# A change to a kernel

A Trainium2 kernel in raw Bass. Each change is traced through the code before it is run; then its result is given, and at the end why.

## The inputs

From the reference program:

~~~python
D_MODEL = 1024
BATCH = 1
SEQ = 256
DEPTH = 2
N_A_LAYERS = DEPTH // 2
N_B_LAYERS = DEPTH - N_A_LAYERS
EPS = 1e-6
PLE_DIM = 256
D_FF = ((8 * D_MODEL // 3 + 255) // 256) * 256
A_KEY_DIM = 128
A_HEADS = D_MODEL // A_KEY_DIM
A_VAL_DIM = D_MODEL // A_HEADS
A_WIDTH = A_HEADS * A_KEY_DIM
A_CHUNK = 64
B_HEADS = 16
B_NOPE = 128
B_ROPE = 64
B_VDIM = 128
B_Q_LORA = 512
B_KV_LORA = 256
Q_BLOCK = 128
ROPE_THETA = 10000.0
CHUNK = 64
NORM_EPS = 1e-6
SB_HEADS = 8
SB_HEAD_DIM = 64
SB_WIDTH = SB_HEADS * SB_HEAD_DIM
POOL_WINDOWS = (2, 4, 8, 16)
POOL_GROUPS = len(POOL_WINDOWS)
POOL_WIDTH = D_MODEL - SB_WIDTH
POOL_GROUP_DIM = POOL_WIDTH // POOL_GROUPS
EVEN_IN_WIDTH = 3 * SB_WIDTH + POOL_WIDTH
EVEN_MIX_WIDTH = SB_WIDTH + POOL_WIDTH
GLA_HEADS = 4
GLA_KEY_WIDTH = D_MODEL // 2
GLA_VALUE_WIDTH = D_MODEL
GLA_KEY_DIM = GLA_KEY_WIDTH // GLA_HEADS
GLA_VALUE_DIM = GLA_VALUE_WIDTH // GLA_HEADS
GLA_GATE_RANK = 16
GLA_TAU = 16.0
FFN_HIDDEN = 2816
CONV_WIDTH = 3
def setup_inputs(seed=0):
    out = dict(first_inputs(seed))
    for name, value in second_inputs(seed + 1).items():
        if name != "x":
            out[name + "_2"] = value
    return out
def setup_inputs(seed=0):
    import zlib
    import numpy as np
    out = dict(_drawn_inputs(seed))
    spreads = {}
    factors = {'a_out_gain': 3.8,
     'kv_norm_in': 8.0,
     'kv_latent_norm': 8.0,
     'b_q_norm': 8.0,
     'mix_norm_even_2': 3.008,
     'sb_q_gain_2': 8.0,
     'sb_k_gain_2': 8.0,
     'mix_norm_odd_2': 3.156,
     'gla_b_a_2': 8.0,
     'gla_o_gain_2': 6.632,
     'ffn_norm_2': 2.941,
     'ffn_conv_b_2': 5.959}
    for name, (base, spread) in spreads.items():
        noise = np.random.default_rng([zlib.crc32(name.encode()), seed]).standard_normal(out[name].shape)
        drawn = base * np.exp(spread * noise) if base else spread * noise
        out[name] = __import__('jax').numpy.asarray(drawn.astype(out[name].dtype))
    for name, factor in factors.items():
        out[name] = (out[name] * factor).astype(out[name].dtype)
    return out
~~~

## The kernel

This version passes the check below. Parts that the changes do not touch are left out, as marked.

~~~python
import numpy as np
from contextlib import ExitStack
import concourse.bass as bass
from concourse import mybir
F32 = mybir.dt.float32
F32R = mybir.dt.float32r
I32 = mybir.dt.int32
ALU = mybir.AluOpType
ACT = mybir.ActivationFunctionType
AX = mybir.AxisListType
P = 128
SEQ = 256
TB = SEQ // P
D = 1024
KD = D // P
# ... lines 16 to 18 left out
A_HEADS = 8
# ... lines 20 to 23 left out
GLA_HEADS = 4
# ... lines 25 to 34 left out
class Segment:
    def __init__(self, name, n, per, T, tiles):
        self.name, self.n, self.per, self.T, self.tiles = name, n, per, T, tiles
        self.base = None
    def unit(self, i, k=0):
        return i * self.per + (self.base + k)
    def cols(self, k):
        return min(self.T, len(self.tiles(0)) - k * self.T) * P
def segments(phases):
    segs = {}
    def add(name, n, per, T, tiles):
        segs[name] = Segment(name, n, per, T, tiles)
    def ffn(name, w_in, w_out):
# ... lines 48 to 52 left out
        add(name + ".first", 1, *opening, lambda i: up(0))
        add(name + ".loop", NJ - 1, 3, 16, lambda i: up(i + 1) + down(i))
        add(name + ".last", 1, 1, 16, lambda i: down(NJ - 1))
    def mixer(name, n, proj, out, first, loop, last, opening=None):
        add(name + ".proj0", 1, *first, lambda i: (opening or proj)(0))
        add(name + ".proj1", 1, *first, lambda i: proj(1))
# ... lines 59 to 67 stand in the diff
        t += [("kv_w_up", k, (2 * p + h) * 256 + 128) for k in range(2) for h in range(2)]
        t += [("b_w_uq", k, ((2 * p) * 192 + 128, (2 * p + 1) * 192 + 128)) for k in range(4)]
# ... lines 70 to 78 left out
    for ph in phases:
        kind, name = ph[0], ph[1]
# ... lines 81 to 88 stand in the diff
            add(name + ".gate", 1, 4, 16, lambda i, w=ph[2]: [(f"ple_w_gate.{w}", k, (2 * m + n) * P)
                                                              for m in range(4) for k in range(KD) for n in range(2)])
        elif kind == "kv":
            add(name, 1, 2, 12, lambda i: [("kv_w_down", k, c) for k in range(KD) for c in (0, P, (256, 256))])
        elif kind == "dq":
            add(name, 1, 3, 11, lambda i: [("b_w_dq", k, n * P) for k in range(KD) for n in range(4)])
        elif kind == "mla":
            mixer(name, B_PAIRS, mla_proj, lambda p: [("b_w_out", 2 * p + k, n * P) for k in range(2) for n in range(KD)],
                  (2, 10), (3, 12), (1, 16), lambda p: mla_proj(p)[8:16] + mla_proj(p)[:8] + mla_proj(p)[16:])
        elif kind == "even":
# ... lines 99 to 138 left out
def build(nc, weights, xT, pT, positions, params, pool_w, w_a2, consts, level_mask, out, phases=PHASES):
# ... lines 140 to 142 left out
    norm_index = {}
# ... lines 144 to 154 left out
    with ExitStack() as ctx:
        sems = {}
        def S(name):
            if name not in sems:
                sems[name] = ctx.enter_context(nc.semaphore(name))
            return sems[name]
        def sb(name, shape, dt=F32):
            return ctx.enter_context(nc.sbuf_tensor(name, shape, dt))
        def need(eng, name, value):
            if type(value) is int and value <= 0:
                return
            eng.wait_ge(S(name), value)
# ... lines 167 to 174 left out
        rstd = sb("rstd", [P, SEQ])
# ... lines 176 to 179 left out
        h_hi = sb("h_hi", [P, 2, SEQ], F32R)
        h_lo = sb("h_lo", [P, 2, SEQ], F32R)
        h_val = sb("h_val", [P, 2, SEQ])
# ... lines 183 to 201 left out
        acc = ctx.enter_context(nc.psum_tensor("acc", [P, 4, 512], F32))
        wk = ctx.enter_context(nc.psum_tensor("wk", [P, 4, 512], F32))
# ... lines 204 to 210 left out
        def param(name, col=0, n=1):
            c0 = PARAMS[name][0]
            if type(col) is int:
                return par[:, c0 + col:c0 + col + n]
            return par[:, bass.ds(col + c0, n)]
# ... lines 216 to 225 left out
        def round_unit(act, seg, i, k):
            slot, turn = stream_at(seg, i, k)
            act.wait_ge(S(f"raw_landed{slot}"), turn * 16 + 16)
            need(act, "unit_used", seg.unit(i, k) - SLOTS + 1)
            n = seg.cols(k)
            nc.scalar.activation(w_hi[slot][:, 0:n], raw[slot][:, 0:n], ACT.Copy).then_inc(S("hi_ready"), 1)
        def round_next(act, seg, i, k):
            if type(i) is int:
                u = seg.unit(i, k) + SLOTS
                if u < n_units:
                    round_unit(act, *order[u])
            elif k + SLOTS < seg.per:
                round_unit(act, seg, i, k + SLOTS)
            else:
                round_unit(act, seg, i + 1, k + SLOTS - seg.per)
        rests_on_dve = [ph[1] + ".loop" for ph in phases if ph[0] in ("ffn", "conv")]
        def dve_rest(v, seg, i, k):
            slot = stream_at(seg, i, k)[0]
            n = seg.cols(k)
            v.wait_ge(S("hi_ready"), seg.unit(i, k) + 1)
            nc.vector.tensor_tensor(w_lo[slot][:, 0:n], raw[slot][:, 0:n], w_hi[slot][:, 0:n].bitcast(F32),
                                    ALU.subtract).then_inc(S(f"lo_ready{slot}"), 1)
        def unit_done(eng, seg, i, k):
            eng.wait_ge(S("unit_used"), seg.unit(i, k) + 1)
        def use_tiles(pe, seg, i, first, handlers, signal=None, at_tile=None, wide=1):
            n_real = len(seg.tiles(0))
            for n, handler in enumerate(handlers):
                k, at = divmod(first + n * wide, seg.T)
                slot, turn = stream_at(seg, i, k)
                if at == 0:
                    pe.wait_ge(S(f"lo_ready{slot}"), turn + 1)
                assert at + wide <= seg.T
                cols = slice(at * P, (at + wide) * P)
                last = handler(w_hi[slot][:, cols], w_lo[slot][:, cols])
                at += wide - 1
                t = k * seg.T + at
                if at == seg.T - 1 or t == n_real - 1:
                    last.then_inc(S("unit_used"), 1)
                elif t == at_tile:
                    last.then_inc(S(signal), 1)
# ... lines 266 to 280 left out
        def out_tiles(n_k):
            return [channel_tile(acc[:, n // 2, n % 2 * SEQ:n % 2 * SEQ + SEQ], h_hi[:, k, :], h_lo[:, k, :])
                    for k in range(n_k) for n in range(KD)]
        def last_outputs(pe, seg, n_k):
            hs = out_tiles(n_k)
            for b in range(4):
                at = (n_k - 1) * KD + 2 * b
                use_tiles(pe, seg, 0, at, hs[at:at + 2], "acc_done" if b < 3 else None, at + 1)
# ... lines 289 to 293 left out
        def dve_add_acc(v, name, factor, last_seg):
            def update(b):
                if b < 3:
                    v.wait_ge(S("acc_done"), 3 * acc_index[name] + b + 1)
# ... lines 298 to 316 left out
        def act_x(act, name, k):
            x_ready(act, name, k // 2 + 1)
            act_free_xhi(act, name)
            nc.scalar.activation(x_of(name)[0][:, k, :], x[:, k, :], ACT.Copy, scale=scale_of(name, k)).then_inc(S("xg_hi"), 1)
        def dve_x(v, name, k):
            v.wait_ge(S("xg_hi"), xg_base[name] + k + 1)
            hi, lo = x_of(name)
            nc.vector.scalar_tensor_tensor(lo[:, k, :], x[:, k, :], scale_of(name, k), hi[:, k, :].bitcast(F32),
                                           ALU.mult, ALU.subtract).then_inc(S("xg_lo"), 1)
# ... lines 326 to 457 left out
        def pe_mean(pe, name):
# ... lines 459 to 469 left out
            last.then_inc(S("mean"), 1)
# ... lines 471 to 489 left out
        def pe_ffn(pe, name):
            first, loop, last = ffn_segs(name)
            n0 = ffn_index[name] * NJ
            xs_hi, xs_lo = x_of(name)
            def up(seg, i, j, opening=False):
                for half in range(2):
                    need(pe, "up_read", 2 * (n0 + j) - 1 + half)
                    hs = []
                    for k in range(KD):
                        for n in range(2):
                            bank = wk[:, half + 2 if opening and name in same_norm else half, :]
                            hs.append(channel_tile(bank[:, n * SEQ:n * SEQ + SEQ], xs_hi[:, k, :], xs_lo[:, k, :],
                                                   start=(k == 0 and n == 0)))
                    if opening and name in same_norm:
# ... lines 504 to 508 left out
                        else:
# ... lines 510 to 512 left out
                            pe.wait_ge(S("rstd_ready"), 2 * norm_index[name] + 2)
# ... lines 514 to 540 left out
        def act_ffn(act, name, conv):
            first, loop, last = ffn_segs(name)
            n0 = ffn_index[name] * NJ
            c0 = conv_index[name] * NJ if conv else 0
            def group(j):
                if conv:
                    for half in range(2):
# ... lines 548 to 550 left out
                        for n in range(2):
                            tile = j * 2 + (22 * half + n)
                            col = (tile + 44 * conv_index[name]) * 4
                            nc.scalar.activation(cv[half][:, n, :], src[:, n, 2:258], ACT.Identity, scale=param("conv", col + 2),
                                                 bias=param("conv", col + 3)).then_inc(S("conv_last"), 1)
# ... lines 556 to 562 left out
            def hidden(j, used, half_used=0):
# ... lines 564 to 568 left out
                nc.scalar.activation(h_hi[:, 0, :], h_val[:, 0, :], ACT.Copy).then_inc(S("h_hi_ready"), 1)
                need(act, "unit_used", used)
                nc.scalar.activation(h_hi[:, 1, :], h_val[:, 1, :], ACT.Copy).then_inc(S("h_hi_ready"), 1)
# ... lines 572 to 583 left out
            def body(j):
                round_next(act, loop, j, 0)
                round_next(act, loop, j, 1)
                group(j + 1)
                hidden(j + 1, loop.unit(j, 3), j + (ffn_index[name] * (NJ - 1) + 1))
                round_next(act, loop, j, 2)
# ... lines 590 to 592 left out
        def dve_ffn(v, name, conv):
            first, loop, last = ffn_segs(name)
# ... lines 595 to 597 left out
            def group(seg, i, j, ahead=()):
                bank = banks[2:4] if seg is first and name in same_norm else banks[0:2]
# ... lines 600 to 606 left out
                nc.vector.tensor_tensor(ff_gate[:, :, o:o + SEQ], bank[0], over_tokens(rstd[:, :], 2), ALU.mult).then_inc(S("up_read"), 1)
# ... lines 608 to 614 left out
                nc.vector.tensor_tensor(ff_up[:, :, o:o + SEQ], bank[1], over_tokens(rstd[:, :], 2), ALU.mult).then_inc(S("up_read"), 1)
# ... lines 616 to 619 left out
                if conv:
                    for half in range(2):
                        src = (ff_gate, ff_up)[half]
                        for n in range(2):
# ... lines 624 to 627 left out
                            nc.vector.scalar_tensor_tensor(cv[2 + half][:, n, :], src[:, n, 1:257], param("conv", col + 1),
                                                           cv[half][:, n, :], ALU.mult, ALU.add).then_inc(S("conv_one"), 1)
# ... lines 630 to 633 left out
                        for n in range(2):
                            col = (j * 2 + (22 * half + n) + 44 * conv_index[name]) * 4
                            v.wait_ge(S("conv_one"), 4 * (c0 + j) + 2 * half + n + 1)
                            nc.vector.scalar_tensor_tensor(cv[4 + half][:, n, :], src[:, n, 0:256], param("conv", col),
                                                           cv[2 + half][:, n, :], ALU.mult, ALU.add).then_inc(S("conv_two"), 1)
# ... lines 639 to 647 left out
                nc.vector.tensor_tensor(h_val[:, :, :], ff_act, cv[5] if conv else ff_up[:, :, 0:SEQ], ALU.mult).then_inc(S("h_ready"), 1)
                for k in range(2):
                    v.wait_ge(S("h_hi_ready"), 2 * (n0 + j) + (k + 1))
                    nc.vector.tensor_tensor(h_lo[:, k, :], h_val[:, k, :], h_hi[:, k, :].bitcast(F32), ALU.subtract).then_inc(S("h_lo_ready"), 1)
# ... lines 652 to 655 left out
            v.wait_ge(S("rstd_ready"), 2 * norm_index[name] + 2)
# ... lines 657 to 667 left out
        class Steps:
            def __init__(self, sem, *names):
                self.sem, self.names = sem, names
            def done(self, ins, name):
                assert name in self.names
                ins.then_inc(S(self.sem), 1)
            def after(self, eng, i, name):
                need(eng, self.sem, i * len(self.names) + (self.names.index(name) + 1))
        def scan(out_, decay, add, first=0.0):
            return nc.vector.tensor_tensor_scan(out_, decay, add, first, ALU.mult, ALU.add)
        def mul(out_, a, b):
            return nc.vector.tensor_tensor(out_, a, b, ALU.mult)
# ... lines 680 to 686 left out
        def tiles(ap, n):
            return ap.rearrange("p (n t) -> p n t", n=n)
        def mixer_segs(name):
            return [segs[f"{name}.{s}"] for s in ("proj0", "proj1", "loop", "out0", "out1")]
        def out_used(name, i):
            _, _, loop, out0, _ = mixer_segs(name)
            if type(i) is int:
                if i == 0:
                    return 0
                if i == loop.n + 1:
                    return out0.unit(0, 1)
            return loop.unit(i - 1, loop.per)
        def proj_place(name, i):
            proj0, proj1, loop, _, _ = mixer_segs(name)
            if type(i) is int and i < 2:
                return (proj0, proj1)[i], 0
            return loop, i - 2
# ... lines 704 to 707 left out
        def side_by_side(*hs):
            return [h for group in zip(*hs) for h in group]
        def x_tiles(dst, start, tokens=False):
            if tokens:
# ... lines 712 to 718 stand in the diff
        HG_P_O = Steps("hgrn_o", "o")
        HG_P_MEAN = Steps("hgrn_o_mean", "mean")
        HG_A_GATES = Steps("hgrn_sigmoids", "f", "minus_f", "log_f", "decays")
        HG_A_OUT_GATE = Steps("hgrn_gate_sigmoid", "sigmoid")
# ... lines 723 to 729 stand in the diff
        HG_A_0 = Steps("hgrn_act_setup", "e0", "e1")
        lb, one_lb = small[:, 0:8], small[:, 8:16]
        def halves(ap, m):
# ... lines 733 to 739 stand in the diff
                    b, n = divmod(slot, 2)
                    for blk in range(TB):
# ... lines 742 to 744 left out
                        last = nc.tensor.matmul(wk[:, 2 + b, c:c + P], keys, queries, start=(n == 0 and blk == 0), stop=True,
                                                skip_group_check=True)
                HG_P_SCORES.done(last, ("round_a", "round_b")[rnd])
            def mean(i):
                HG_A_SQUARE.after(pe, i, "square")
# ... lines 750 to 809 stand in the diff
                HG_P_MEAN.after(act, i, "mean")
                HG_A_OUT.done(nc.scalar.activation(hg_ln, wk[:, 3, 0:SEQ], ACT.Ln, bias=eps[:, :]), "ln")
                HG_A_OUT.after(act, i, "ln")
                HG_A_OUT.done(nc.scalar.activation(hg_rms, hg_ln, ACT.Exp, scale=-0.5), "rms")
            def sigmoids(i):
# ... lines 815 to 824 stand in the diff
                HG_A_GATES.done(nc.scalar.activation(hg_lf, hg_r[:, 0:SEQ], ACT.Ln, scale=one_lb[:, h], bias=lb[:, h]), "log_f")
            def decays(i):
                HG_V_PREP.after(act, i, "diff")
                HG_A_GATES.done(nc.scalar.activation(hg_ex, hg_diff, ACT.Exp), "decays")
# ... lines 829 to 849 stand in the diff
            HG_A_0.done(nc.scalar.activation(small[:, 16:24], small[:, 32:40], ACT.Exp), "e0")
            HG_A_0.done(nc.scalar.activation(small[:, 24:32], small[:, 40:48], ACT.Exp), "e1")
            round_next(act, proj0, 0, 1)
            act_rstd(act, "hgrn")
            sigmoids(0)
            HG_V_0.after(act, 0, "one_minus")
            log_f(0)
            round_next(act, proj0, 0, 2)
# ... lines 858 to 889 stand in the diff
            def prepare(i):
                HG_A_GATES.after(v, i, "minus_f")
# ... lines 892 to 904 left out
                HG_V_PREP.done(nc.vector.tensor_tensor(diff_k[:, 896:1024], hg_b[:, P - 1:P].to_broadcast([P, P]), hg_b[:, 0:P],
                                                       ALU.subtract), "diff")
            def scaled(i):
                HG_A_GATES.after(v, i, "decays")
                for level in range(LEVELS + 1):
                    m = 64 >> level if level < LEVELS else P
                    q_up, k_low = halves(hg_q, m)[1], halves(hg_k, m)[0]
                    qt_up, kt_low = halves(tiles(hg_qt, 8)[:, level, :], m)[1], halves(tiles(hg_kt, 8)[:, level, :], m)[0]
                    c = slice(level * P, level * P + P)
                    mul(qt_up, q_up, hg_ex[:, c].rearrange("p (n m) -> p n m", m=m))
# ... lines 915 to 926 stand in the diff
                    if n:
                        HG_V_GATHER.after(v, i, "ab"[rnd] + str(n - 1))
                    elif rnd:
# ... lines 930 to 932 left out
                    HG_V_GATHER.done(nc.vector.copy_predicated(blocks, mask8[:, level, :].unsqueeze(1).to_broadcast([P, 2, P]), data),
                                     "ab"[rnd] + str(n))
# ... lines 935 to 971 stand in the diff
            HG_V_0.done(nc.vector.reciprocal(small[:, 56:64], small[:, 48:56]), "recip")
            HG_V_0.after(v, 0, "recip")
            HG_V_0.done(mul(lb, small[:, 16:24], small[:, 56:64]), "lb")
            HG_V_0.after(v, 0, "lb")
            HG_V_0.done(nc.vector.tensor_scalar(one_lb, lb, -1.0, 1.0, ALU.mult, ALU.add), "one_minus")
            nc.vector.memset(small[:, 62:63], 0.0)
            nc.vector.memset(hg_qt, 0.0)
            nc.vector.memset(hg_kt, 0.0)
# ... lines 980 to 998 stand in the diff
            top = small[:, 48:56]
            HG_V_0.done(nc.vector.tensor_tensor(top, l0, l1, ALU.max), "max")
            HG_V_0.after(v, 0, "max")
            HG_V_0.done(nc.vector.tensor_tensor(small[:, 32:40], l0, top, ALU.subtract), "m0")
            HG_V_0.done(nc.vector.tensor_tensor(small[:, 40:48], l1, top, ALU.subtract), "m1")
        pl_gate, pl_sig = take(512, 512)
        PL_V = Steps("ple_gate", "scaled", "mixed", "added")
        PL_A = Steps("ple_sigmoid", "sigmoid")
# ... lines 1007 to 1009 left out
        def pe_ple(pe, name):
            inp, gate, p0 = segs[name + ".in"], segs[name + ".gate"], ple_index[name]
# ... lines 1012 to 1015 left out
            hs = [channel_tile(acc[:, m, n * SEQ:n * SEQ + SEQ], xs_hi[:, k, :], xs_lo[:, k, :], k == 0 and n == 0)
# ... lines 1017 to 1023 left out
            pe.wait_ge(S("rstd_ready"), 2 * norm_index[name] + 2)
# ... lines 1025 to 1029 left out
        def act_ple(act, name):
            inp, gate, p0 = segs[name + ".in"], segs[name + ".gate"], ple_index[name]
            act.wait_ge(S("p_landed"), 16 * p0 + 16)
            nc.scalar.activation(c_hi[:, :, :], p_in, ACT.Copy).then_inc(S("ple_p_hi"), 1)
# ... lines 1034 to 1045 left out
        def dve_ple_p(v, name):
            p0 = ple_index[name]
            v.wait_ge(S("ple_p_hi"), p0 + 1)
            nc.vector.tensor_tensor(c_lo[:, :, :], p_in, c_hi[:, :, :].bitcast(F32), ALU.subtract).then_inc(S("ple_p_lo"), 1)
        def dve_ple(v, name):
            gate, p0 = segs[name + ".gate"], ple_index[name]
            v.wait_ge(S("rstd_ready"), 2 * norm_index[name] + 2)
# ... lines 1053 to 1066 left out
        _, la_sq, la_ln, la_rms, la_n, kr_in, kr_a, kr_b = take(1600, 1024, 256, 256, 1024, 256, 256, 256)
        def latent_of(name):
            return (2, "mean256", "kv_latent_norm", c_hi, c_lo) if name == "kv" else (4, "mean512", "b_q_norm", q_hi, q_lo)
        def pe_latent(pe, name):
            seg, li = segs[name], latent_index[name]
            nk, mean = latent_of(name)[:2]
# ... lines 1073 to 1080 left out
            pe.wait_ge(S("rstd_ready"), 2 * norm_index[name] + 1)
            pe_mla_keys(pe, 0, 0)
            pe_latent_mean(pe, name)
        def pe_latent_mean(pe, name):
            li = latent_index[name]
            nk, mean = latent_of(name)[:2]
            LA_A.after(pe, li, "square")
            for k in range(nk):
                last = nc.tensor.matmul(wk[:, 0, 0:SEQ], const(mean), la_sq[:, k * SEQ:k * SEQ + SEQ], start=(k == 0), stop=(k == nk - 1),
                                        skip_group_check=True)
            LA_PE.done(last, "mean")
            if name == "kv":
                pe.wait_ge(S("kr_scaled"), 1)
                nc.tensor.matmul(wk[:, 1, SEQ:512], const("rotate"), kr_in, start=True, stop=True, skip_group_check=True).then_inc(S("kr_rotated"), 1)
# ... lines 1095 to 1097 left out
        def act_latent(act, name):
            seg, li = segs[name], latent_index[name]
            nk, _, _, hi, _ = latent_of(name)
# ... lines 1101 to 1119 left out
        def dve_latent(v, name):
            seg, li = segs[name], latent_index[name]
            nk, _, gain, hi, lo = latent_of(name)
# ... lines 1123 to 1125 left out
            v.wait_ge(S("rstd_ready"), 2 * norm_index[name] + 2)
            unit_done(v, seg, 0, seg.per - 1)
            LA_V.done(nc.vector.tensor_tensor(lat[:, 0:2, :], tiles(wk[:, 0, :], 2), over_tokens(rstd[:, :], 2), ALU.mult), "first")
            if name == "kv":
                LA_V.done(nc.vector.memset(la_ln, 0.0), "second")
                mul(kr_in, wk[:, 1, 0:SEQ], rstd[:, :]).then_inc(S("kr_scaled"), 1)
# ... lines 1132 to 1134 left out
                mul(kr_b, wk[:, 1, SEQ:512], sin[:, :]).then_inc(S("kr_turned"), 1)
                v.wait_ge(S("kr_turned"), 1)
                nc.vector.tensor_tensor(k_rope[:, :], kr_a, kr_b, ALU.add).then_inc(S("kr_turned"), 1)
# ... lines 1138 to 1174 left out
        ml_qn, ml_qr0, ml_qa, ml_qb, _, ml_kn, ml_vt, ml_v, ml_s, ml_e, ml_p, ml_pt, ml_stat, ml_qr = take(
# ... lines 1176 to 1189 left out
        def pe_mla_keys(pe, i, first):
            hs = [channel_tile(wk[:, 2, h * SEQ:h * SEQ + SEQ], c_hi[:, k, :], c_lo[:, k, :], h == 0 and k == 0)
# ... lines 1192 to 1195 left out
        def pe_mla(pe):
            proj0, _, loop, out0, out1 = mixer_segs("mla")
            def project(i):
                seg = proj_place("mla", i)
                opening = type(i) is int and i == 0
                first = 8 if opening else 0
# ... lines 1202 to 1205 left out
                hs = [channel_tile(wk[:, 0, h * SEQ:h * SEQ + SEQ], q_hi[:, k, :], q_lo[:, k, :], h == 0 and k == 0)
# ... lines 1207 to 1220 left out
            def scores(i):
# ... lines 1222 to 1224 left out
                for h in range(2):
                    for b, (c, n) in enumerate(((0, P), (P, SEQ))):
# ... lines 1227 to 1229 left out
                        last = nc.tensor.matmul(wk[:, 2 + h, c:c + n], ml_qr[:, q], k_rope[:, 0:n], start=False, stop=True,
                                                skip_group_check=True)
# ... lines 1232 to 1238 left out
            def o(i):
                ML_V_PT.after(pe, i, "pt")
                for h in range(2):
                    v0, v1 = (ml_v[:, b * SEQ + h * P:b * SEQ + h * P + P] for b in range(2))
# ... lines 1243 to 1246 left out
            def body(i, has_next=True, has_last=True):
                scores(i)
                if has_next:
                    project(i + 1)
                    ML_V_PROJ.after(pe, i + 1, "v_tmp")
                else:
                    ML_V_OUT.after(pe, i - 1, "lo")
                    use_tiles(pe, out0, 0, 0, out_tiles(2))
                transpose(i)
                if has_next:
                    rotate(i + 1)
                    if has_last:
                        ML_V_OUT.after(pe, i - 1, "lo")
                        use_tiles(pe, loop, i - 1, 20, out_tiles(2))
                o(i)
# ... lines 1262 to 1282 left out
            def hi(i):
                ML_V_OUT.after(act, i, "o")
                need(act, "unit_used", out_used("mla", i))
                ML_A_OUT.done(nc.scalar.activation(h_hi[:, :, :], h_val[:, :, :], ACT.Copy), "hi")
            def body(i):
                hi(i - 1)
                exp(i)
                for k in range(loop.per):
                    round_next(act, loop, i - 1, k)
# ... lines 1292 to 1349 left out
            def lo(i):
                ML_V_OUT.after(v, i, "o")
                ML_A_OUT.after(v, i, "hi")
                ML_V_OUT.done(nc.vector.tensor_tensor(h_lo[:, :, :], h_val[:, :, :], h_hi[:, :, :].bitcast(F32), ALU.subtract), "lo")
            def body(i, has_next=True, has_last=True):
                if has_last:
                    out(i - 1)
                ML_V_PROJ.after(v, i, "v_tmp")
                ML_V_SOFT.done(nc.vector.tensor_copy(ml_v, ml_vt), "v")
                if has_last:
                    lo(i - 1)
                scores(i)
                if has_next:
                    nope(i + 1)
                softmax(i)
                if has_next:
                    ML_V_SOFT.after(v, i, "v")
                    keys_values(i + 1)
                ML_P_PT.after(v, i, "t")
                ML_V_PT.done(nc.vector.tensor_copy(tiles(ml_pt, 2), wk[:, 2:4, 0:384]), "pt")
                if has_next:
                    rotate(i + 1)
# ... lines 1372 to 1448 left out
            opening_tiles(pe, "even", (proj0, 0), qk_tiles, 2)
# ... lines 1450 to 1502 left out
            def hi(i):
                EV_V_OUT.after(act, i, "pool")
                need(act, "unit_used", out_used("even", i))
                EV_A_OUT.done(nc.scalar.activation(h_hi[:, :, :], h_val[:, :, :], ACT.Copy), "hi")
# ... lines 1507 to 1542 left out
            def values(i):
                unit_done(v, *proj_place("even", i), 1)
                EV_P_O.after(v, i - 1, "pooled")
                for name, buf, c in (("v", ev_v, 0), ("xb", ev_xb, P)):
                    for b in range(TB):
                        last = nc.vector.tensor_scalar(buf[:, b * P:b * P + P], wk[:, 1, c + b * SEQ:c + b * SEQ + P],
                                                       rstd_tok[:, 2 * b:2 * b + 1], None, ALU.mult)
                    EV_V_VALUES.done(last, name)
# ... lines 1551 to 1576 left out
            def lo(i):
                EV_A_OUT.after(v, i, "hi")
                EV_V_OUT.done(nc.vector.tensor_tensor(h_lo[:, :, :], h_val[:, :, :], h_hi[:, :, :].bitcast(F32), ALU.subtract), "lo")
# ... lines 1580 to 1727 left out
            def hi(i):
                OD_V_OUT.after(act, i, "y")
                need(act, "unit_used", out_used("odd", i))
                OD_A_OUT.done(nc.scalar.activation(h_hi[:, :, :], h_val[:, :, :], ACT.Copy), "hi")
# ... lines 1732 to 1802 left out
            def values(i):
                seg, at = proj_place("odd", i)
                unit_done(v, seg, at, 47 // seg.T)
                OD_P_O.after(v, i - 1, "o")
                for b in range(TB):
                    last = nc.vector.tensor_scalar(od_v[:, b * SEQ:b * SEQ + SEQ], wk[:, 2, b * SEQ:b * SEQ + SEQ],
                                                   rstd_tok[:, 2 * b:2 * b + 1], None, ALU.mult)
                OD_V_V.done(last, "v")
# ... lines 1811 to 1818 left out
            def y(i):
                OD_V_OUT.after(v, i, "normed")
                OD_A_SILU.after(v, i, "silu")
                OD_A_OUT.after(v, i - 1, "hi")
                OD_V_OUT.after(v, i - 1, "lo")
                for n in range(2):
                    last = nc.vector.scalar_tensor_tensor(h_val[:, n, :], od_n[:, n * SEQ:n * SEQ + SEQ], param("gla_o_gain_2", n),
                                                          od_sr[:, n * SEQ:n * SEQ + SEQ], ALU.mult, ALU.mult)
                OD_V_OUT.done(last, "y")
            def lo(i):
                OD_A_OUT.after(v, i, "hi")
                OD_V_OUT.done(nc.vector.tensor_tensor(h_lo[:, :, :], h_val[:, :, :], h_hi[:, :, :].bitcast(F32), ALU.subtract), "lo")
# ... lines 1831 to 2014 left out
    before = (j < s) * 1.0
# ... lines 2016 to 2074 left out
~~~

## The check

Each version is built for the chip and then run in the instruction-level simulator with its race detector on. The run must end, and the outputs must be finite and agree with the reference within bounds. A version can fail by a data race, a semaphore race, a deadlock, NaN or inf, wrong values, a read of memory that it has not written, or a refusal by the build. The simulator fills memory that was never written with NaN and refuses most reads of bytes that still belong to an earlier tile. The race detector takes semaphore waits and drains, with what follows from them, as order. Queue order serves between TensorE's matmuls and transposes, except in the row-tile case below; on another engine it does not order a compute instruction's write after an earlier compute instruction's read, whatever the distance. It also counts as data races, when nothing orders them, two engines on one PSUM bank and 32-partition quadrant, reads included; two matmuls from different row tiles of one tiling mode into one bank and quadrant; and two Pool instructions in which different Q7 cores both read or both write the same 16 partitions, the cores being counted from each operand's start partition. A wait on an engine's compute instruction covers its earlier compute instructions. Most reads of SBUF or PSUM bytes last written under another tensor's name are refused, padding included.

## Change 1, to the kernel above

~~~diff
--- before.py
+++ after.py
@@ -59,9 +59,12 @@
         add(name + ".loop", n - 2, *loop, lambda i: proj(i + 2) + out(i))
         add(name + ".out0", 1, *last, lambda i: out(n - 2))
         add(name + ".out1", 1, *last, lambda i: out(n - 1))
-    def hgrn_proj(h):
-        t = [("a_w_in", k, c * D + h * P) for k in range(KD) for c in (1, 0)]
-        return t + [("a_w_in", k, c * D + h * P) for c in (3, 2) for k in range(KD)]
+    def hgrn_gates(h):
+        return [("a_w_in", k, c * D + h * P) for k in range(KD) for c in (1, 0)] + [("a_w_in", k, 3 * D + h * P) for k in range(KD)]
+    def hgrn_values(h):
+        return [("a_w_in", k, 2 * D + (h + n) * P) for k in range(KD) for n in range(2)]
+    def hgrn_out(h):
+        return [("a_w_out", h, n * P) for n in range(KD)]
     def mla_proj(p):
         t = [("b_w_uq", k, (2 * p + h) * 192) for h in range(2) for k in range(4)]
         t += [("kv_w_up", k, (2 * p + h) * 256) for h in range(2) for k in range(2)]
@@ -81,8 +84,12 @@
         if kind in ("ffn", "conv"):
             ffn(name, *ph[2:4])
         elif kind == "hgrn":
-            mixer(name, A_HEADS, hgrn_proj, lambda h: [("a_w_out", h, n * P) for n in range(KD)],
-                  (3, 11), (3, 14), (1, 8))
+            add(name + ".proj0", 1, 3, 14, lambda i: hgrn_gates(0) + hgrn_values(0))
+            add(name + ".proj1", 1, 2, 12, lambda i: hgrn_gates(1))
+            add(name + ".loop", A_HEADS // 2 - 1, 6, 14, lambda r: hgrn_gates(2 * r + 2) + hgrn_values(2 * r + 2) + hgrn_gates(2 * r + 3)
+                + hgrn_out(2 * r) + hgrn_out(2 * r + 1))
+            add(name + ".out0", 1, 1, 8, lambda i: hgrn_out(A_HEADS - 2))
+            add(name + ".out1", 1, 1, 8, lambda i: hgrn_out(A_HEADS - 1))
         elif kind == "ple":
             add(name + ".in", 1, 1, 16, lambda i, w=ph[2]: [(f"ple_w_in.{w}", k, (2 * m + n) * P)
                                                             for m in range(4) for k in range(2) for n in range(2)])
@@ -712,7 +719,7 @@
                 return [token_tile(dst, x_hi[:, k, :], x_lo[:, k, :], start and k == 0) for k in range(KD)]
             return [channel_tile(dst, x_hi[:, k, :], x_lo[:, k, :], start and k == 0) for k in range(KD)]
         hg_f, hg_r, hg_q, hg_k, hg_lf, hg_b, hg_ex, hg_qt, hg_kt, hg_st, hg_v, hg_g, hg_sg, hg_sq, hg_ln, hg_rms, hg_n = take(
-            256, 512, 256, 256, 256, 256, 2048, 2048, 2048, 384, 256, 256, 256, 256, 256, 256, 256)
+            256, 512, 256, 256, 256, 256, 2048, 2048, 2048, 384, 512, 512, 256, 256, 256, 256, 256)
         hg_diff = tmp[:, :, :].rearrange("p k t -> p (k t)")
         HG_ROUNDS = ((LEVELS, 0, 1, 2), (3, 4, 5, 6))
         HG_P_SCORES = Steps("hgrn_scores", "round_a", "across", "round_b")
@@ -723,7 +730,8 @@
         HG_A_SQUARE = Steps("hgrn_square", "square")
         HG_A_OUT = Steps("hgrn_act_out", "ln", "rms", "hi")
         HG_V_PREP = Steps("hgrn_prepared", "f", "q", "k", "b", "diff", "scaled")
-        HG_V_VALUES = Steps("hgrn_values", "v", "gate")
+        HG_V_VALUES = Steps("hgrn_pair_values", "v")
+        HG_V_GATE = Steps("hgrn_gates", "gate")
         HG_V_GATHER = Steps("hgrn_gathered", "a0", "a1", "a2", "a3", "across", "b0", "b1", "b2", "b3")
         HG_V_OUT = Steps("hgrn_out", "normed", "y", "lo")
         HG_V_0 = Steps("hgrn_setup", "max", "m0", "m1", "sum", "recip", "lb", "one_minus", "zeroed")
@@ -733,7 +741,7 @@
             view = ap.rearrange("p (n h m) -> p n h m", h=2, m=m)
             return view[:, :, 0, :], view[:, :, 1, :]
         def pe_hgrn(pe):
-            proj0, _, loop, out0, out1 = mixer_segs("hgrn")
+            proj0, proj1, loop, out0, out1 = mixer_segs("hgrn")
             kt, qt = tiles(hg_kt, 8), tiles(hg_qt, 8)
             def round_(i, rnd):
                 for slot, level in enumerate(HG_ROUNDS[rnd]):
@@ -750,60 +758,73 @@
                 HG_P_MEAN.done(nc.tensor.matmul(wk[:, 3, 0:SEQ], const("mean128"), hg_sq, start=True, stop=True,
                                                 skip_group_check=True), "mean")
             f_q = side_by_side(x_tiles(wk[:, 0, 0:SEQ], True), x_tiles(wk[:, 0, SEQ:512], False))
-            def body(i, has_next=True, has_last=True):
-                seg = proj_place("hgrn", i + 1)
+            g_tiles = x_tiles(wk[:, 1, 0:SEQ], True)
+            def value_tiles(bank):
+                return x_tiles(lambda b: wk[:, bank, b * SEQ:b * SEQ + SEQ], True, tokens=True)
+            def body(i, kind, seg=None, first=0, pair=None):
+                has_next, has_last = kind != "last", kind != "first"
                 if has_next:
                     if has_last:
                         HG_V_GATHER.after(pe, i - 1, "across")
                     else:
                         HG_V_PREP.after(pe, i, "q")
-                    use_tiles(pe, *seg, 0, f_q[:8])
+                    use_tiles(pe, *seg, first, f_q[:8])
                 if has_last:
                     mean(i - 1)
                 if has_next:
-                    use_tiles(pe, *seg, 8, f_q[8:], "hgrn_f_q_done", 15)
-                if has_next and not has_last:
-                    HG_V_VALUES.after(pe, i, "gate")
-                    use_tiles(pe, *seg, 16, x_tiles(wk[:, 1, 0:SEQ], True) + token_x)
+                    use_tiles(pe, *seg, first + 8, f_q[8:], "hgrn_f_q_done" if kind != "even" else None, first + 15)
+                if kind in ("first", "odd"):
+                    HG_V_GATE.after(pe, i, "gate")
+                    use_tiles(pe, *seg, first + 16, g_tiles, "hgrn_g_done" if kind == "odd" else None, first + 23)
                 HG_V_PREP.after(pe, i, "scaled")
                 if has_last:
                     HG_V_OUT.after(pe, i - 1, "normed")
+                else:
+                    HG_V_VALUES.after(pe, pair, "v")
                 round_(i, 0)
-                if has_next and has_last:
-                    HG_V_VALUES.after(pe, i, "gate")
-                    use_tiles(pe, *seg, 16, x_tiles(wk[:, 1, 0:SEQ], True) + token_x)
+                if kind == "odd":
+                    HG_V_GATE.after(pe, i + 1, "gate")
+                    use_tiles(pe, *seg, first + 24, value_tiles(1)[:4], wide=2)
+                elif kind == "even":
+                    HG_V_VALUES.after(pe, pair, "v")
+                    use_tiles(pe, *seg, first + 16, g_tiles)
                 if has_next:
                     HG_V_PREP.after(pe, i + 1, "q")
                 else:
                     HG_V_GATHER.after(pe, i - 1, "across")
                 HG_P_SCORES.done(nc.tensor.matmul(wk[:, 0, 0:P], kt[:, LEVELS, 0:P], qt[:, LEVELS, P:SEQ], start=True, stop=True,
                                                   skip_group_check=True), "across")
-                if not has_next:
+                if kind == "last":
                     HG_V_OUT.after(pe, i - 1, "lo")
                     use_tiles(pe, out0, 0, 0, out_tiles(1))
                 HG_V_GATHER.after(pe, i, "a3")
                 round_(i, 1)
-                if has_last and has_next:
+                if kind == "odd":
+                    use_tiles(pe, *seg, first + 32, value_tiles(1)[4:], wide=2)
+                elif kind == "even":
                     HG_V_OUT.after(pe, i - 1, "lo")
-                    use_tiles(pe, *seg, 32, out_tiles(1))
+                    use_tiles(pe, *seg, first + 24, out_tiles(2))
                 HG_V_GATHER.after(pe, i, "b3")
-                HG_V_VALUES.after(pe, i, "v")
-                nc.tensor.matmul(wk[:, 2, 0:SEQ], hg_v[:, 0:P], hg_st[:, 0:SEQ], start=True, stop=False, skip_group_check=True)
-                HG_P_O.done(nc.tensor.matmul(wk[:, 2, P:SEQ], hg_v[:, P:SEQ], hg_st[:, SEQ:384], start=False, stop=True,
+                HG_V_VALUES.after(pe, pair, "v")
+                v0, v1 = (hg_v[:, c:c + P] for c in ((0, SEQ) if kind in ("first", "even") else (P, SEQ + P)))
+                nc.tensor.matmul(wk[:, 2, 0:SEQ], v0, hg_st[:, 0:SEQ], start=True, stop=False, skip_group_check=True)
+                HG_P_O.done(nc.tensor.matmul(wk[:, 2, P:SEQ], v1, hg_st[:, SEQ:384], start=False, stop=True,
                                              skip_group_check=True), "o")
-            token_x = x_tiles(lambda b: wk[:, 1, SEQ + b * P:SEQ + b * P + P], False, tokens=True)
             opening_tiles(pe, "hgrn", (proj0, 0), f_q, 2)
-            use_tiles(pe, proj0, 0, 16, x_tiles(wk[:, 1, 0:SEQ], True))
+            use_tiles(pe, proj0, 0, 16, g_tiles)
             pe_mean(pe, "hgrn")
             pe_clear_acc(pe, "hgrn")
-            use_tiles(pe, proj0, 0, 24, token_x)
-            body(0, has_last=False)
+            use_tiles(pe, proj0, 0, 24, value_tiles(2), wide=2)
+            body(0, "first", (proj1, 0), pair=0)
             with pe.Fori(0, loop.n) as r:
-                body(r + 1)
-            body(A_HEADS - 1, has_next=False)
+                body(r * 2 + 1, "odd", (loop, r), 0, pair=r)
+                body(r * 2 + 2, "even", (loop, r), 40, pair=r + 1)
+            body(A_HEADS - 1, "last", pair=A_HEADS // 2 - 1)
             mean(A_HEADS - 1)
             HG_V_OUT.after(pe, A_HEADS - 1, "lo")
-            last_outputs(pe, out1, 1)
+            hs = out_tiles(2)[KD:]
+            for b in range(4):
+                use_tiles(pe, out1, 0, 2 * b, hs[2 * b:2 * b + 2], "acc_done" if b < 3 else None, 2 * b + 1)
         def act_hgrn(act):
             proj0, proj1, loop, out0, out1 = mixer_segs("hgrn")
             def rms(i):
@@ -815,10 +836,10 @@
                 HG_V_PREP.after(act, i, "f")
                 HG_A_GATES.done(nc.scalar.activation(hg_r[:, 0:SEQ], hg_f, ACT.Sigmoid), "f")
                 HG_A_GATES.done(nc.scalar.activation(hg_r[:, SEQ:512], hg_f, ACT.Sigmoid, scale=-1.0), "minus_f")
-            def out_sigmoid(i):
-                HG_V_VALUES.after(act, i, "gate")
+            def out_sigmoid(i, slot):
+                HG_V_GATE.after(act, i, "gate")
                 HG_V_OUT.after(act, i - 1, "y")
-                HG_A_OUT_GATE.done(nc.scalar.activation(hg_sg, hg_g, ACT.Sigmoid), "sigmoid")
+                HG_A_OUT_GATE.done(nc.scalar.activation(hg_sg, tiles(hg_g, 2)[:, slot, :], ACT.Sigmoid), "sigmoid")
             def log_f(i):
                 h = bass.ds(i, 1)
                 HG_A_GATES.after(act, i, "f")
@@ -829,21 +850,25 @@
             def square(i):
                 HG_P_O.after(act, i, "o")
                 HG_A_SQUARE.done(nc.scalar.activation(hg_sq, wk[:, 2, 0:SEQ], ACT.Square), "square")
-            def hi(i):
+            def hi(i, slot, r):
                 HG_V_OUT.after(act, i, "y")
-                need(act, "unit_used", out_used("hgrn", i))
-                HG_A_OUT.done(nc.scalar.activation(h_hi[:, 0, :], h_val[:, 0, :], ACT.Copy), "hi")
-            def body(i):
+                need(act, "unit_used", loop.unit(r, 0))
+                HG_A_OUT.done(nc.scalar.activation(h_hi[:, slot, :], h_val[:, slot, :], ACT.Copy), "hi")
+            def body(i, slot, r):
                 rms(i - 1)
                 sigmoids(i + 1)
-                out_sigmoid(i)
+                out_sigmoid(i, slot)
                 log_f(i + 1)
-                hi(i - 1)
-                round_next(act, loop, i - 1, 0)
+                hi(i - 1, 1 - slot, r)
+                k = 0 if slot else 3
+                round_next(act, loop, r, k)
                 decays(i + 1)
-                round_next(act, loop, i - 1, 1)
+                round_next(act, loop, r, k + 1)
                 square(i)
-                round_next(act, loop, i - 1, 2)
+                round_next(act, loop, r, k + 2)
+            def bodies(r):
+                body(r * 2 + 1, 1, r)
+                body(r * 2 + 2, 0, r)
             act_norm(act, "hgrn")
             round_next(act, proj0, 0, 0)
             HG_V_0.after(act, 0, "m1")
@@ -858,32 +883,27 @@
             decays(0)
             round_next(act, proj1, 0, 0)
             sigmoids(1)
-            out_sigmoid(0)
+            out_sigmoid(0, 0)
             log_f(1)
             round_next(act, proj1, 0, 1)
             decays(1)
             square(0)
-            round_next(act, proj1, 0, 2)
             with act.Fori(0, loop.n - 1) as r:
-                body(r + 1)
-            body(loop.n)
+                bodies(r)
+            bodies(loop.n - 1)
             rms(A_HEADS - 2)
-            out_sigmoid(A_HEADS - 1)
-            hi(A_HEADS - 2)
+            out_sigmoid(A_HEADS - 1, 1)
+            hi(A_HEADS - 2, 0, loop.n)
             square(A_HEADS - 1)
             round_next(act, out0, 0, 0)
             rms(A_HEADS - 1)
-            hi(A_HEADS - 1)
+            hi(A_HEADS - 1, 1, loop.n)
         def dve_hgrn(v):
-            proj0, _, loop, _, out1 = mixer_segs("hgrn")
+            proj0, proj1, loop, _, out1 = mixer_segs("hgrn")
             dve_rstd(v, "hgrn")
             blocks = hg_st.rearrange("p (b t) -> p b t", b=3)[:, 0:3:2, :]
             diff_q, diff_k = hg_diff[:, 0:1024], hg_diff[:, 1024:2048]
             def f(i):
-                if type(i) is int and i == 0:
-                    v.wait_ge(S("mean"), norm_index["hgrn"] + 1)
-                else:
-                    v.wait_ge(S("hgrn_f_q_done"), i)
                 HG_V_PREP.done(mul(hg_f, wk[:, 0, 0:SEQ], rstd[:, :]), "f")
             def q(i):
                 HG_V_PREP.done(nc.vector.scalar_tensor_tensor(hg_q, wk[:, 0, SEQ:512], A_SCALE, rstd[:, :], ALU.mult, ALU.mult), "q")
@@ -915,12 +935,14 @@
                     c = slice(1024 + level * P, 1024 + level * P + P)
                     last = mul(kt_low, k_low, hg_ex[:, c].rearrange("p (n m) -> p n m", m=m))
                 HG_V_PREP.done(last, "scaled")
-            def value_gate(i):
+            def values(bank):
                 for b in range(TB):
-                    last = nc.vector.tensor_scalar(hg_v[:, b * P:b * P + P], wk[:, 1, SEQ + b * P:SEQ + b * P + P],
+                    last = nc.vector.tensor_scalar(hg_v[:, b * SEQ:b * SEQ + SEQ], wk[:, bank, b * SEQ:b * SEQ + SEQ],
                                                    rstd_tok[:, 2 * b:2 * b + 1], None, ALU.mult)
                 HG_V_VALUES.done(last, "v")
-                HG_V_VALUES.done(mul(hg_g, wk[:, 1, 0:SEQ], rstd[:, :]), "gate")
+            def gate(i, slot):
+                HG_A_OUT_GATE.after(v, i - 2, "sigmoid")
+                HG_V_GATE.done(mul(tiles(hg_g, 2)[:, slot, :], wk[:, 1, 0:SEQ], rstd[:, :]), "gate")
             def gather(i, rnd):
                 HG_P_SCORES.after(v, i, ("round_a", "round_b")[rnd])
                 for n, level in enumerate(HG_ROUNDS[rnd]):
@@ -935,37 +957,54 @@
             def normed(i):
                 HG_A_OUT.after(v, i, "rms")
                 HG_V_OUT.done(mul(hg_n, wk[:, 2, 0:SEQ], hg_rms), "normed")
-            def y(i):
+            def y(i, slot):
                 HG_V_OUT.after(v, i, "normed")
                 HG_A_OUT_GATE.after(v, i, "sigmoid")
-                HG_V_OUT.done(nc.vector.scalar_tensor_tensor(h_val[:, 0, :], hg_n, param("a_out_gain"), hg_sg, ALU.mult, ALU.mult), "y")
-            def lo(i):
+                HG_V_OUT.done(nc.vector.scalar_tensor_tensor(h_val[:, slot, :], hg_n, param("a_out_gain"), hg_sg, ALU.mult, ALU.mult), "y")
+            def lo(i, slot):
                 HG_A_OUT.after(v, i, "hi")
-                HG_V_OUT.done(nc.vector.tensor_tensor(h_lo[:, 0, :], h_val[:, 0, :], h_hi[:, 0, :].bitcast(F32), ALU.subtract), "lo")
-            def body(i, has_next=True, has_last=True):
+                HG_V_OUT.done(nc.vector.tensor_tensor(h_lo[:, slot, :], h_val[:, slot, :], h_hi[:, slot, :].bitcast(F32), ALU.subtract), "lo")
+            def body(i, kind, r=None):
+                has_next, has_last = kind != "last", kind != "first"
+                slot = 1 if kind in ("odd", "last") else 0
                 if has_last:
                     normed(i - 1)
+                if kind == "first":
+                    v.wait_ge(S("hgrn_f_q_done"), 1)
+                elif kind == "odd":
+                    v.wait_ge(S("hgrn_f_q_done"), r + 2)
+                elif kind == "even":
+                    unit_done(v, loop, r, 3)
                 if has_next:
                     f(i + 1)
                 if has_last:
-                    y(i - 1)
+                    y(i - 1, 1 - slot)
                     HG_P_O.after(v, i - 1, "o")
-                if not has_next:
-                    lo(i - 1)
+                if kind == "last":
+                    lo(i - 1, 1 - slot)
+                if kind == "first":
+                    unit_done(v, proj1, 0, 1)
+                    gate(i + 1, 1 - slot)
+                elif kind == "odd":
+                    v.wait_ge(S("hgrn_g_done"), r + 1)
+                    gate(i + 1, 1 - slot)
                 gather(i, 0)
                 if has_next:
                     q(i + 1)
                     prepare(i + 1)
                     if has_last:
-                        lo(i - 1)
+                        lo(i - 1, 1 - slot)
                 HG_P_SCORES.after(v, i, "across")
                 HG_V_GATHER.done(nc.vector.tensor_copy(hg_st[:, P:SEQ], wk[:, 0, 0:P]), "across")
                 gather(i, 1)
                 if has_next:
                     scaled(i + 1)
+                if kind == "odd":
                     HG_P_O.after(v, i, "o")
-                    HG_A_OUT_GATE.after(v, i, "sigmoid")
-                    value_gate(i + 1)
+                    values(1)
+                elif kind == "even":
+                    HG_P_O.after(v, i, "o")
+                    gate(i + 1, 1)
             HG_A_0.after(v, 0, "e1")
             HG_V_0.done(nc.vector.tensor_tensor(small[:, 48:56], small[:, 16:24], small[:, 24:32], ALU.add), "sum")
             HG_V_0.after(v, 0, "sum")
@@ -980,19 +1019,22 @@
             HG_V_0.done(nc.vector.memset(hg_st, 0.0), "zeroed")
             HG_V_0.after(v, 0, "zeroed")
             v.wait_ge(S("mask_landed"), 16)
+            v.wait_ge(S("mean"), norm_index["hgrn"] + 1)
             f(0)
             q(0)
             unit_done(v, proj0, 0, 2)
-            value_gate(0)
+            gate(0, 0)
+            values(2)
             prepare(0)
             scaled(0)
-            body(0, has_last=False)
+            body(0, "first")
             with v.Fori(0, loop.n) as r:
-                body(r + 1)
-            body(A_HEADS - 1, has_next=False)
+                body(r * 2 + 1, "odd", r)
+                body(r * 2 + 2, "even", r)
+            body(A_HEADS - 1, "last")
             normed(A_HEADS - 1)
-            y(A_HEADS - 1)
-            lo(A_HEADS - 1)
+            y(A_HEADS - 1, 1)
+            lo(A_HEADS - 1, 1)
             return dve_add_acc(v, "hgrn", 1.0, out1)
         def dve_hgrn_bounds(v):
             l0, l1 = param("a_lb_logits", 0, 8), param("a_lb_logits", 8, 8)
~~~

### Trace

1. Hunks in order.
 - Segments: `hgrn_proj` is split into gates (24 tiles) and values (16); out (8) gets its own function. proj0 is 3x14, proj1 2x12, loop 3 trips of 6x14, and out0/out1 1x8.
 - `take`: `hg_v` and `hg_g` go from 256 to 512 columns.
 - Semaphores: `hgrn_pair_values`, `hgrn_gates` and `hgrn_g_done` are new.
 - PE: `body` gets kinds and pair values. Values land in wk bank 2 at the opening, then in bank 1. Two heads' outputs are issued together.
 - ACT: `slot` for `hg_g`, `h_val` and `h_hi`, six `round_next` per trip.
 - DVE: `values` and `gate` are separate, waits move out of `f`, and `y`/`lo` take slots. The setup takes `mean` and then values from bank 2.

2. Tile counts. proj0 is 24+16 = 40 of 42, proj1 is 24 of 24. The loop is 24+16+24+8+8 = 80 of 84, so unit 5 holds tiles 70..79. PE odd uses 0..15 (f, q), 16..23 (g), 24..31 and 32..39 (values, wide 2). PE even, with `first` = 40, uses 40..55, 56..63 and 64..79. All 80 are covered in list order.

3. Can a wide pair straddle a unit? Tile 24 is unit 1 at 10; pairs start at 10, 12, then unit 2 at 0 through 10. `assert at + wide <= seg.T` holds. In proj0 the pair ending at 27 has at = 13 and the pair ending at 39 is `n_real - 1`, so both signal `unit_used`.

4. Signals. Odd: tile 15 is unit 1 at 1, giving `hgrn_f_q_done`; tile 23 is unit 1 at 9, giving `hgrn_g_done`. In proj1 (T = 12) tile 15 is at 3, and tile 23 ends the unit. Even: tile 55 is 3*14+13, so it raises `unit_used`, which matches `unit_done(v, loop, r, 3)`. The f_q count is 1 after the first body and r+2 after odd trip r; DVE waits for 1 and r+2. `hgrn_g_done` reaches r+1, as waited. Counts agree.

5. Heads. Trip 0: odd i=1 loads gates 2 and values 2,3; even i=2 loads gates 3 and emits outputs 0,1. Middle trip r=1: bodies 3 and 4, gates 4 and 5, outputs 2,3. Last r=2: bodies 5 and 6, gates 6 and 7, outputs 4,5. out0 and out1 then take heads 6 and 7. `out_tiles(2)[KD:]` selects k=1, where head 7's slot is 1.

6. `hg_v` layout: `values` writes b*256 plus n*128. Even heads read columns 0 and 256, odd heads 128 and 384. Value index: opening is 0, odd trip r makes r+1; PE uses pair=r for i=2r+1 and r+1 for 2r+2. DVE overwrites `hg_v` only after `HG_P_O.after(v, i, "o")` of the odd head, the pair's last reader. Closed there.

7. Is bank 1 shared safely? In odd, g waits `HG_V_GATE.after(pe, i, "gate")`, values wait `HG_V_GATE.after(pe, i + 1, "gate")`, and even's g waits `HG_V_VALUES.after(pe, pair, "v")`. DVE's `values(1)` and even `gate` both follow `HG_P_O.after(v, i, "o")`. That matmul is issued behind the tiles, and the Trainium skill's TensorE page states that matmuls complete in program order. No reader overlaps a writer.

8. Banks 0, 2 and 3 in the body. Even f/q end at tile 55, then g moves to bank 1; the across matmul waits for q(i+1). Bank 2 is rewritten by `round_(i, 0)` after normed(i-1), which follows rms and thus the mean and square. In the first body it waits for pair 0's "v". Ordered.

9. `hg_g`: gate(i) writes parity slot i and waits for sigmoid(i-2), the old reader. For i = 0 and 1 the count is -1 and 0, skipped by `need`. `out_sigmoid(1, 1)` reads what gate(1, 1) wrote. `hg_sg` is still held by `HG_V_OUT.after(act, i - 1, "y")`.

10. `h_hi` slots: `need(act, "unit_used", loop.unit(r, 0))` is base+6r, so trip r-1's unit 5, its last outputs, is finished. hi(6) and hi(7) wait for `loop.unit(3, 0)`. out0 reads slot 0 only, while hi(7) writes slot 1. `h_lo` follows "hi". The rewrite of `h_val` in `y` comes after "normed", counted behind lo two heads earlier, and lo had waited for ACT's hi. Both slots close.

11. Does ACT's rounding deadlock? Odd `round_next(.., 2)` needs unit 2, whose last tiles 40 and 41 are used in PE's even body. That body first waits only for across of i, already met before `square(i)`. Even unit 4 ends at tile 69, among the outputs; ACT does hi(i-1) and decays(i+1) before that wait, and DVE's lo(i-1) needs only these and earlier gates. Unit 5 precedes P_O. Odd unit 1 ends at tile 27, after gate(i+1), which needs only sigmoid(i-1). No cycle appears.

12. The removed end-of-body `HG_P_O` wait in "first" also guarded `hg_st`. The next body keeps `HG_P_O.after(v, i - 1, "o")` ahead of gather. The lost sigmoid wait has moved into `gate`.

13. Streams: the loop's 6 units double the former 3. Bases shift by one unit in total. The lines of `stream_at` and `SLOTS` are left out; segments of 1, 2 and 4 units already exist. `take` grows by 512 fp32, 2 KiB; its total is not printed.

14. Opening. DVE waits for `mean`, issued after all f/q/g tiles, before f(0), and for `unit_done(v, proj0, 0, 2)` before gate and values(2). PE runs `pe_mean`, `pe_clear_acc`, then `value_tiles(2)` into bank 2 with no printed wait. Does the norm's mean lie in bank 2, where ACT or DVE might be reading it? Those lines are left out. `pe_latent` waits `rstd_ready` before `pe_mla_keys` writes bank 2, which is a hint in that direction but not proof: the same wait could serve another purpose. This remains the one place that the printed lines do not close.

15. Value handlers: `x_tiles` with tokens has 8 entries over k and two 256-wide halves, filling exactly 512 fp32, one bank. Start handling for the two halves sits in left-out `token_tile`; the odd mixer's bank 2 has the same 2x256 layout, read by its `values`.

16. Weighing: counts, slots and waits agree through first, middle and last trips. The riskiest new access in the printed body is the rewrite of bank 1 by paired values, closed by `HG_V_GATE.after(pe, i + 1, "gate")`. The remaining doubt is bank 2 at the opening, which would be a data race. The forecast is a pass.

Verdict before the run: it passes the check (chance of passing: 69 in 100).

### Result

The version passed the check. It also gave the right result on a Trainium2 chip.

## Why change 1 passed

A near version deadlocked:

~~~text
DeadlockException: Deadlock detected!
simulate(): machine quiescent with 58 timeline(s) still parked — deadlock:
  core 0 I-10836: parked on SemWait { wait: SyncWait { sync_type: semaphore, id: 108, ant_name: Some("lo_ready1"), wait_mode: sem_ge_reg, wait_value: None, wait_reg: Some("SP_tmp_119") }, receive_overhead_ns: 0 }
  core 0 I-1236: parked on SemWait { wait: SyncWait { sync_type: semaphore, id: 136, ant_name: Some("hgrn_prepared"), wait_mode: sem_ge_imm, wait_value: Some(11), wait_reg: None }, receive_overhead_ns: 8 }
[cut]
~~~

From that version to this one:

~~~diff
--- before.py
+++ after.py
@@ -773,8 +773,8 @@
                     mean(i - 1)
                 if has_next:
-                    use_tiles(pe, *seg, first + 8, f_q[8:], "hgrn_f_q_done", first + 15)
+                    use_tiles(pe, *seg, first + 8, f_q[8:], "hgrn_f_q_done" if kind != "even" else None, first + 15)
                 if kind in ("first", "odd"):
                     HG_V_GATE.after(pe, i, "gate")
-                    use_tiles(pe, *seg, first + 16, g_tiles, "hgrn_g_done", first + 23)
+                    use_tiles(pe, *seg, first + 16, g_tiles, "hgrn_g_done" if kind == "odd" else None, first + 23)
                 HG_V_PREP.after(pe, i, "scaled")
                 if has_last:
@@ -900,5 +900,5 @@
             hi(A_HEADS - 1, 1, loop.n)
         def dve_hgrn(v):
-            proj0, _, loop, _, out1 = mixer_segs("hgrn")
+            proj0, proj1, loop, _, out1 = mixer_segs("hgrn")
             dve_rstd(v, "hgrn")
             blocks = hg_st.rearrange("p (b t) -> p b t", b=3)[:, 0:3:2, :]
@@ -984,8 +984,8 @@
                     lo(i - 1, 1 - slot)
                 if kind == "first":
-                    v.wait_ge(S("hgrn_g_done"), 1)
+                    unit_done(v, proj1, 0, 1)
                     gate(i + 1, 1 - slot)
                 elif kind == "odd":
-                    v.wait_ge(S("hgrn_g_done"), r + 2)
+                    v.wait_ge(S("hgrn_g_done"), r + 1)
                     gate(i + 1, 1 - slot)
                 gather(i, 0)
~~~

The easiest place to break is how DVE learns that g tiles are in bank 1. In `use_tiles` a unit's last tile goes to `last.then_inc(S("unit_used"), 1)`, and the named signal stands only in the `elif t == at_tile`. In the first body g ends at tile 23, which is place 11 of proj1's unit 1 (T = 12), so a named signal there is never raised.

This version has DVE wait `unit_done(v, proj1, 0, 1)` there. Odd trips end g at place 9 of unit 1, so they do raise `hgrn_g_done`, once per trip, and `r + 1` is the right count.

The near version waited `v.wait_ge(S("hgrn_g_done"), 1)` in the first body. PE reaches the next possible increment only in the loop, after gathers of head 0 that DVE has not begun. DVE therefore never reaches `prepare(1)`. The message shows a wait for `hgrn_prepared` at 11 = 6 + 5, which is "diff" of head 1: likely ACT's `decays(1)`. The `lo_ready1` wait is likely a follower. The near version's `r + 2` in odd trips would also be one too high, since only `r + 1` increments exist by then (not run). The rule comes from the code. Even f/q ends at place 13 of unit 3, so its `None` changes nothing; `unit_done(v, loop, r, 3)` covers it.

The trace in hindsight. Step 4 decided it: "tile 23 ends the unit", and `hgrn_g_done` counts only odd trips. It did not quote `unit_done(v, proj1, 0, 1)`, the wait that covers the first body, and step 16 named bank 1's rewrite as the riskiest place instead.

Step 11 is false twice. "which needs only sigmoid(i-1)": an odd body's `gate(i + 1, 1 - slot)` also stands behind `v.wait_ge(S("hgrn_g_done"), r + 1)`, the kind of wait that hung nearby. "needs only these and earlier gates": `lo(i - 1, 1 - slot)` also stands behind `gather(i, 0)`, which waits for the scores.

Steps 13, 14 and 15 rested on left-out lines. The pass settles, for the check, the opening's bank 2, the space and the value handlers' start flags.

To carry over. When tiles are regrouped into units of another size, check whether each signalled tile is now a unit's last, because this `use_tiles` then raises `unit_used` in place of the named signal; recount every wait on both.
